# A change to a kernel

A Trainium2 kernel in Tile. Each change is traced through the code before it is run; then its result is given, and at the end why.

## The inputs

From the reference program:

~~~python
D_MODEL = 1024
BATCH = 1
SEQ = 512
DEPTH = 2
GRID_W = 64
CTX_LEN = 256
N_EVEN = (DEPTH + 1) // 2
N_ODD = DEPTH // 2
EPS = 1e-6
NEG_INF = -1e30
N_MOD = 6
ROPE_THETA = 10000.0
ROT_AXIS = 32
A_HEADS = 4
A_HD = 64
A_VD = 2 * A_HD
A_QK = A_HEADS * 2 * A_HD
A_V = A_HEADS * A_VD
Q_BLOCK = 128
B_HEADS = 4
B_DK = 128
B_DV = 128
B_W = B_HEADS * B_DV
B_CONV = 4
B_CHUNK = 64
C_WIDTH = 512
C_BLOCKS = 8
C_BD = C_WIDTH // C_BLOCKS
C_CONV = 4
C_POW = 8.0
D_HEADS = 8
D_KV = 2
D_GROUP = D_HEADS // D_KV
D_HD = 64
WINDOW = 128
D_BLOCK = 128
FFN = 2816
FFN_CONV = 3
EVEN_SPLIT = (A_QK, A_QK, A_V, 3 * B_W, B_W, 2 * B_HEADS, 2 * B_HEADS)
EVEN_IN = sum(EVEN_SPLIT)
EVEN_OUT = A_V + B_W
ODD_SPLIT = (C_WIDTH, C_WIDTH, D_HEADS * D_HD, D_KV * D_HD, D_KV * D_HD)
ODD_IN = sum(ODD_SPLIT)
ODD_OUT = C_WIDTH + D_HEADS * D_HD
kernel_name = 'hybrid_diffusion_prefix_backbone'
~~~

The reference program's inputs, by name, type and shape:

~~~text
x: float32 [1, 512, 1024]
c: float32 [1, 1024]
ctx: float32 [1, 256, 1024]
c_ctx: float32 [1024]
w_ada: float32 [2, 1024, 6144]
b_ada: float32 [2, 6144]
norm_mix: float32 [2, 1024]
norm_ffn: float32 [2, 1024]
ffn_w_up: float32 [2, 1024, 5632]
ffn_conv: float32 [2, 3, 5632]
ffn_w_down: float32 [2, 2816, 1024]
final_norm: float32 [1024]
ev_w_in: float32 [1, 1024, 3600]
ev_w_out: float32 [1, 1024, 1024]
diff_lambda: float32 [1, 4, 64]
diff_subln: float32 [1, 128]
gdn_conv: float32 [1, 4, 1536]
gdn_a_log: float32 [1, 2, 4]
gdn_dt_bias: float32 [1, 2, 4]
gdn_norm: float32 [1, 128]
od_w_in: float32 [1, 1024, 1792]
od_w_out: float32 [1, 1024, 1024]
lru_conv: float32 [1, 4, 512]
lru_conv_b: float32 [1, 512]
lru_wa: float32 [1, 2, 8, 64, 64]
lru_ba: float32 [1, 2, 512]
lru_wx: float32 [1, 2, 8, 64, 64]
lru_bx: float32 [1, 2, 512]
lru_lambda: float32 [1, 2, 512]
swa_sink: float32 [1, 8]
~~~

## The kernel

This version passes the check below. Parts that the changes do not touch are left out, as marked.

~~~python
import math
from contextlib import ExitStack, contextmanager
import numpy as np
import concourse.bass as bass
import concourse.tile as tile
from concourse import mybir
F32 = mybir.dt.float32
F32R = mybir.dt.float32r
BF16 = mybir.dt.bfloat16
AF = mybir.ActivationFunctionType
ALU = mybir.AluOpType
AX = mybir.AxisListType
PSUM = bass.MemoryType.PSUM
DRAM = bass.MemoryType.DRAM
P = 128
D = 1024
KT = D // P
NC = 256
NL = 512
T = NC + NL
NCH = T // P
FFN = 2816
NH = FFN // P
EPS = 1e-6
NEG = -1e30
BIG = 1024
C0 = NC
L0C = 2 * NC
_SM = {}
_NSM = 0
def _reg(name, n):
    global _NSM
    _SM[name] = (_NSM, n)
    _NSM += n
# ... lines 35 to 40 left out
_CN = {}
_NCN = 0
def _regc(name, n):
    global _NCN
    _CN[name] = (_NCN, n)
    _NCN += n
for _n, _w in (("ident", 128), ("trif", 128), ("trir", 128), ("jrev", 128), ("mbf", 128), ("mbr", 128), ("xinit", 256),
               ("cos", 512), ("sin", 512), ("eps", 1), ("lnq", 1), ("lnk", 1), ("ones", 128)):
    _regc(_n, _w)
def _consts():
    c = np.zeros((P, _NCN), np.float32)
    def put(n, v):
        o, w = _CN[n]
        c[:, o:o + w] = v
# ... lines 55 to 68 left out
    col = np.tile(np.arange(64, dtype=np.float32), NL // 64)
# ... lines 70 to 78 left out
    put("sin", sin)
    put("eps", EPS)
    put("lnq", -0.5 * math.log(128.0) - math.log(2.0))
    put("lnk", -math.log(2.0))
    put("ones", 1.0)
    return c
GROUPS0 = (4, 4, 4, 4, 3, 3)
GROUPS1 = GROUPS0
L1ORD = (4, 5, 6, 7, 0, 1, 2, 3, 8)
SEGS0 = ((NC, T), (0, NC))
SEGS1 = ((NC, NC + 256), (NC + 256, T))
def _mt(w, cols):
    n = len(cols) // P
    a = np.asarray(w)[:, cols]
    k = a.shape[0] // P
    return np.ascontiguousarray(a.reshape(k, P, n, P).transpose(2, 1, 0, 3))
def _fm(v):
    v = np.asarray(v).reshape(-1, P)
    return v.T
# ... lines 98 to 103 left out
    def put(n, v):
        o, w = _SM[n]
        sm[:, o:o + w] = v
# ... lines 107 to 161 left out
    def __init__(self, t):
        self.t = t
    def __getitem__(self, i):
        return self.t[i[0], i[1].start - NC:i[1].stop - NC]
class Norm:
    def __init__(self, k, xs, alloc):
        self.k, self.nc, self.xs, self.alloc = k, k.nc, xs, alloc
        self.acc = alloc([P, T], F32, "acc")
        self.r = k.slot([P, T], F32, "rstd", k.sp)
    def add(self, m, seg=(0, T)):
        nc, a = self.nc, slice(*seg)
        if m == 0:
            nc.scalar.activation(self.acc[:, a], self.xs[0][:, a], AF.Square)
            return
        self.sq = self.alloc([P, T], F32, "sq")
        nc.scalar.activation(self.sq[:, a], self.xs[m][:, a], AF.Square)
        if m < KT - 1:
            nc.vector.tensor_tensor(self.acc[:, a], self.acc[:, a], self.sq[:, a], op=ALU.add)
    def finish(self, ps, seg=(0, T)):
        nc, (a, b) = self.nc, seg
        for i, j in ((NC, T), (0, NC)):
            i, j = max(i, a), min(j, b)
            if i < j:
                nc.tensor.matmul(ps[:, 256 + i:256 + j], self.k.c("ones"), self.acc[:, i:j], start=True, stop=False)
                nc.tensor.matmul(ps[:, 256 + i:256 + j], self.k.c("ones"), self.sq[:, i:j], start=False, stop=True)
        self.k.rstd_from(ps[:, 256 + a:256 + b], b - a, 1.0 / D, self.r[:, a:b])
        return self.r
class K:
    def __init__(self, ctx, tc, ap, out, dbg=None):
        self.tc, self.nc, self.ap, self.out = tc, tc.nc, ap, out
        self.dbg = dbg or {}
        self.ctx = ctx
        self.n = 0
        self.nw = 0
        self.lopool = LOPOOL
        self.whx = None
        nc = self.nc
        self.cp = ctx.enter_context(tc.tile_pool(name="cp", bufs=1))
        self.wr = ctx.enter_context(tc.tile_pool(name="wr", bufs=WRAW))
        self.sp = ctx.enter_context(tc.tile_pool(name="sp", bufs=SLOTS))
        self.whl = ctx.enter_context(tc.tile_pool(name="whl", bufs=WHL))
        self.cur = self.sp
        self.smt = self.cp.tile([P, _NSM], F32, name="smt")
        self.cst = self.cp.tile([P, _NCN], F32, name="cst")
        nc.sync.dma_start(self.smt, ap["sm"])
        nc.sync.dma_start(self.cst, ap["cst"])
    def nm(self, s):
        self.n += 1
        return f"{s}_{self.n}"
    def sm(self, name, i=None, n=1):
        o, w = _SM[name]
        return self.smt[:, o:o + w] if i is None else self.smt[:, o + i:o + i + n]
    def c(self, name):
        o, w = _CN[name]
        return self.cst[:, o:o + w]
    def slot(self, shape, dt=F32, nm="s", pool=None, **kw):
        return (pool or self.cur).tile(shape, dt, tag="s", name=self.nm(nm), **kw)
    @contextmanager
    def slots(self, nm, n):
        with self.tc.tile_pool(name=nm, bufs=n, reuse_waits="tile") as p:
            old, self.cur = self.cur, p
            yield p
            self.cur = old
    def small(self, n, nm="t"):
        return self.cp.tile([P, n], F32, name=self.nm(nm))
    def big(self, nm="big", tag="big"):
        return self.pp.tile([P, BIG], F32, tag=tag, bufs=self.pcfg[tag], name=self.nm(nm))
    def sml(self, nm="sml", tag="sml"):
        return self.pp.tile([P, 512], F32, tag=tag, bufs=self.pcfg[tag], name=self.nm(nm))
    def gs(self, nm="gs"):
        return self.sml(nm, "gs")
    @contextmanager
    def psum(self, nm, **cfg):
        with self.tc.tile_pool(name=nm, bufs=1, space=PSUM, reuse_waits="tile") as pp:
            old = getattr(self, "pp", None), getattr(self, "pcfg", None)
            self.pp, self.pcfg = pp, cfg
            yield
            self.pp, self.pcfg = old
    @contextmanager
    def third(self):
        with self.tc.tile_pool(name=self.nm("whx"), bufs=2, reuse_waits="tile") as self.whx:
            yield
        self.whx = None
    def dump(self, name, t):
        if name in self.dbg:
            self.nc.sync.dma_start(self.dbg[name], t)
    def wload(self, src, nk, w=P):
        nc = self.nc
        raw = self.wr.tile([P, nk, w], F32, tag="raw", bufs=WRAW, name=self.nm("raw"))
        nc.sync.dma_start(raw, src)
        step = 4 * P // w if w >= P else nk
        his, los = [], []
        for a in range(0, nk, step):
            b = min(a + step, nk)
            self.nw += 1
            pool, n = (self.whx, 2) if self.whx and self.nw % 6 >= 4 else (self.whl, WHL)
            hi = pool.tile([P, b - a, w], F32R, tag="hi", bufs=n, name=self.nm("hi"))
            lo = pool.tile([P, b - a, w], F32R, tag="lo", bufs=n, name=self.nm("lo"))
            nc.scalar.activation(hi, raw[:, a:b], AF.Copy)
            eng = nc.gpsimd if self.lopool and self.nw % self.lopool == 0 else nc.vector
            eng.tensor_tensor(lo, raw[:, a:b], hi.bitcast(F32), op=ALU.subtract)
            his += [hi[:, i, :] for i in range(b - a)]
            los += [lo[:, i, :] for i in range(b - a)]
        return his, los
    def mm3(self, W, xs, segs):
        nc = self.nc
        hi, lo = W
        last = len(xs) - 1
        for n, (xh, xl) in enumerate(xs):
            for ps, a, b in segs:
                nc.tensor.matmul(ps, hi[n], xh[:, a:b], start=n == 0, stop=False)
                nc.tensor.matmul(ps, hi[n], xl[:, a:b], start=False, stop=False)
            for ps, a, b in segs:
                nc.tensor.matmul(ps, lo[n], xh[:, a:b], start=False, stop=n == last)
    def mm3_joint(self, Ws, pss, xs, segs):
        nc = self.nc
        last = len(xs) - 1
        for a, b in segs:
            for n, (xh, xl) in enumerate(xs):
                for (hi, lo), ps in zip(Ws, pss):
                    o = ps[:, 256 + a:256 + b]
                    nc.tensor.matmul(o, hi[n], xh[:, a:b], start=n == 0, stop=False)
                    nc.tensor.matmul(o, lo[n], xh[:, a:b], start=False, stop=False)
                    nc.tensor.matmul(o, hi[n], xl[:, a:b], start=False, stop=n == last)
    def proj_joint(self, srcs, u, segs, nm="pj", tag="big"):
        Ws = [self.wload(src, KT) for src in srcs]
        pss = [self.big(nm, tag) for _ in srcs]
        self.mm3_joint(Ws, pss, u, segs)
        return pss
    def segs(self, ps, lat=True, cx=True):
        r = []
        if lat:
            r.append((ps[:, 512:1024], NC, T))
        if cx:
            r.append((ps[:, 256:512], 0, NC))
        return r
    def split(self, y, w=T, pool=None, hpool=None, **kw):
        nc = self.nc
        h = self.slot([P, T], F32R, "h", pool or hpool, **kw)
        l = self.slot([P, T], F32R, "l", pool, **kw)
        a = T - w
        nc.scalar.activation(h[:, a:T], y, AF.Copy)
        nc.vector.tensor_tensor(l[:, a:T], y, h[:, a:T].bitcast(F32), op=ALU.subtract)
        return h, l
    def rstd_from(self, ps_ap, w, scale, out, lnbias=None):
        nc = self.nc
        nc.scalar.activation(out, ps_ap, AF.Ln, bias=self.c("eps"), scale=scale)
        if lnbias is None:
            nc.scalar.activation(out, out, AF.Exp, scale=-0.5)
        else:
            nc.scalar.activation(out, out, AF.Exp, scale=-0.5, bias=lnbias)
        return out
    def modulate(self, xs, A, B, r, segs=SEGS0, us=None, vp=None):
        nc = self.nc
        for a, b in segs:
            st = 0 if a >= NC else 1
            for kt in range(KT):
                h, l = us[kt][0][:, a:b], us[kt][1][:, a:b]
                if vp is None:
                    v = self.slot([P, b - a], F32, "v")
                else:
                    v = vp.tile([P, NL], F32, tag="v", name=self.nm("v"), bufs=NV)[:, 0:b - a]
                Bk = B[st][:, kt:kt + 1]
                nc.vector.scalar_tensor_tensor(v, xs[kt][:, a:b], A[st][:, kt:kt + 1], r[:, a:b], op0=ALU.mult, op1=ALU.mult)
                nc.scalar.activation(h, v, AF.Identity, bias=Bk)
                nc.vector.scalar_tensor_tensor(l, v, Bk, h.bitcast(F32), op0=ALU.add, op1=ALU.subtract)
        return us
    def useg(self, pool):
        return [(self.slot([P, T], F32R, "uh", pool), self.slot([P, T], F32R, "ul", pool)) for _ in range(KT)]
    def conv(self, ps, taps, pl, y, lat_only=False, bias=None, main=None):
        nc = self.nc
        k = len(taps)
        m = pl if main is None else main
        a0 = NC if lat_only else 0
        if bias is None:
            nc.scalar.activation(y[:, a0:T], ps[:, 256 + a0:1024], AF.Copy, scale=taps[m])
        else:
            nc.scalar.activation(y[:, a0:T], ps[:, 256 + a0:1024], AF.Identity, scale=taps[m], bias=bias)
        regs = ((NC, T),) if lat_only else ((0, NC), (NC, T))
        for i in range(k):
            s = i - pl
            if i == m:
                continue
            for a, b in regs:
                o0, o1 = max(a, a - s), min(b, b - s)
                nc.vector.scalar_tensor_tensor(y[:, o0:o1], ps[:, 256 + o0 + s:256 + o1 + s], taps[i], y[:, o0:o1],
                                               op0=ALU.mult, op1=ALU.add)
    def log1p_exp_neg_abs(self, x, n, nm):
# ... lines 350 to 355 left out
        nc.vector.tensor_scalar(q, e, 2.0, None, op0=ALU.add)
        nc.vector.reciprocal(q, q)
        nc.vector.tensor_tensor(z, e, q, op=ALU.mult)
        nc.vector.tensor_tensor(z2, z, z, op=ALU.mult)
# ... lines 360 to 365 left out
    def softplus(self, x, n, nm):
        nc = self.nc
        q = self.log1p_exp_neg_abs(x, n, nm)
        nc.vector.scalar_tensor_tensor(q, x, 0.0, q, op0=ALU.max, op1=ALU.add)
        return q
    def ada_init(self):
        nc = self.nc
        self.sv = self.small(16, "sv")
        nc.scalar.activation(self.sv, self.sm("c"), AF.Tanh, scale=0.5)
        nc.vector.scalar_tensor_tensor(self.sv, self.sv, 1.0, self.sm("c"), op0=ALU.add, op1=ALU.mult)
        nc.vector.tensor_scalar(self.sv, self.sv, 0.5, None, op0=ALU.mult)
        nl = self.small(8, "nl")
        nc.vector.tensor_scalar(nl, self.sm("llam"), -1.0, None, op0=ALU.mult)
        sp = self.softplus(nl, 8, "spl")
        self.Aneg = self.small(8, "Aneg")
        nc.vector.tensor_scalar(self.Aneg, sp, -4.0, None, op0=ALU.mult)
        self.Apos = self.small(8, "Apos")
        nc.vector.tensor_scalar(self.Apos, sp, 4.0, None, op0=ALU.mult)
        self.hb = self.small(16, "hb")
        o0 = _SM["lba"][0]
        nc.vector.tensor_scalar(self.hb, self.smt[:, o0:o0 + 16], 0.5, None, op0=ALU.mult)
        self.mod = [[self.small(48, f"mod{l}{s}") for s in range(2)] for l in range(2)]
    def ada0(self, j, tag="sml"):
        nc = self.nc
        ps = self.sml("adaps", tag)
        for half in range(4):
            raw = self.wr.tile([P, 2, 512], F32, tag="raw", bufs=WRAW, name=self.nm("adaw"))
            nc.sync.dma_start(raw, self.ap["ada0"][j][:, half * 2:half * 2 + 2, :])
            for k in range(2):
                kt = half * 2 + k
                nc.tensor.matmul(ps[0:2, :], self.sv[:, 2 * kt:2 * kt + 2], raw[:, k, :], start=kt == 0, stop=kt == KT - 1)
        rows = self.cp.tile([2, 512], F32, tag="rows", name=self.nm("rows"), bufs=1)
        nc.scalar.activation(rows, ps[0:2, :], AF.Copy)
        p2 = ps
        for f in range(4):
            nc.tensor.matmul(p2[:, 2 * f:2 * f + 2], rows[:, f * P:(f + 1) * P], self.c("ident")[0:2, 0:2], start=True, stop=True)
        v = p2[:, 0:8].rearrange("p (f s) -> p s f", s=2)
        for s in range(2):
            nc.vector.tensor_tensor(self.mod[0][s][:, 4 * j:4 * j + 4], v[:, s, :], self.sm("b_ada0", 4 * j, 4), op=ALU.add)
    def srow_init(self, pool, silu=True):
        nc = self.nc
        t = pool.tile([P, 3, D], F32, tag="srow", name=self.nm("srow"), bufs=1)
        self.srow, self.junk = t[:, 0:2, :], t[:, 2, :]
        nc.sync.dma_start(self.srow.rearrange("p s d -> p (s d)"), self.ap["crow"].to_broadcast([P, 2 * D]))
        if silu:
            nc.scalar.activation(self.srow, self.srow, AF.Silu)
        else:
            for s in range(2):
                nc.scalar.activation(self.junk, self.srow[:, s, :], AF.Tanh, scale=0.5)
                nc.vector.tensor_scalar(self.srow[:, s, :], self.srow[:, s, :], 0.5, None, op0=ALU.mult)
                nc.vector.scalar_tensor_tensor(self.srow[:, s, :], self.junk, 1.0, self.srow[:, s, :], op0=ALU.add, op1=ALU.mult)
    def ada_vec(self, src, l, j, streams, pool, raw=None):
        nc = self.nc
        raw = raw or self.wr.tile([P, D], F32, tag="raw", bufs=WRAW, name=self.nm("ada1w"))
        nc.sync.dma_start(raw, src)
        junk = self.junk
        col = lambda s: self.mod[l][s][:, j:j + 1]
        if pool:
            nc.gpsimd.tensor_tensor(junk, raw, self.srow[:, 0, :], op=ALU.mult)
            nc.scalar.activation(junk, junk, AF.Copy, accum_out=col(0))
        elif streams == 2:
            nc.vector.scalar_tensor_tensor(junk, raw, 1.0, self.srow[:, 0, :], op0=ALU.mult, op1=ALU.mult, accum_out=col(0))
        if streams == 2 or not pool:
            i = streams - 1
            nc.vector.scalar_tensor_tensor(raw, raw, 1.0, self.srow[:, i, :], op0=ALU.mult, op1=ALU.mult, accum_out=col(i))
    def ada0_next(self, n):
        for _ in range(n):
            j = self.a0next
            self.ada_vec(self.ap["ada0t"][j - 16], 0, j, 2, True)
            self.a0next += 1
    def ada_bias(self, l, j0, j1, streams=2):
        for s in range(streams):
            m = self.mod[l][s][:, j0:j1]
            self.nc.vector.tensor_tensor(m, m, self.sm(f"b_ada{l}", j0, j1 - j0), op=ALU.add)
    def AB(self, l, m, g, streams=2):
        nc = self.nc
        A, B = [], []
        for s in range(streams):
            a = self.small(8, "A")
            nc.vector.scalar_tensor_tensor(a, self.mod[l][s][:, 8 * (m + 1):8 * (m + 2)], 1.0, self.sm(g), op0=ALU.add, op1=ALU.mult)
            A.append(a)
            B.append(self.mod[l][s][:, 8 * m:8 * (m + 1)])
        return A, B
    def loadx(self, pool=None):
        xs = []
        for kt in range(KT):
            x = self.slot([P, T], F32, "x", pool)
            self.nc.sync.dma_start(x, self.ap["xT"][:, kt, :])
            xs.append(x)
        return xs
    def resid(self, xs, m, ps, segs, l, mi):
        nc = self.nc
        for a, b in segs:
            nc.vector.scalar_tensor_tensor(xs[m][:, a:b], ps[:, 256 + a:256 + b],
                                           self.mod[l][0 if a >= NC else 1][:, 8 * mi + m:8 * mi + m + 1],
                                           xs[m][:, a:b], op0=ALU.mult, op1=ALU.add)
    def headnorm(self, os, nrm, gain, extra=None):
# ... lines 463 to 471 left out
        f = nrm.rearrange("p h t -> p (h t)")
        self.rstd_from(f, n * T, 1.0 / P, f)
        for i, o in enumerate(os):
            nc.vector.scalar_tensor_tensor(o, o, gain, nrm[:, i, :], op0=ALU.mult, op1=ALU.mult)
            if extra is not None:
                nc.gpsimd.tensor_tensor(o, o, extra[i], op=ALU.mult)
    def lam_prep(self):
        nc = self.nc
# ... lines 480 to 491 left out
        self.sg = self.small(1, "sg")
        nc.vector.tensor_scalar(self.sg, self.sm("subln"), 1.0 - lam_init, None, op0=ALU.mult)
    def attn_head(self, h, qk, Vh, o, pool, ae):
        nc = self.nc
        ident = self.c("ident")
        for (t0, nt, k1) in ((2, 2, T), (4, 2, T), (0, 2, NC)):
            nkt = k1 // P
            wts = [pool.tile([P, 3, 256], F32, tag="wT", name=self.nm("wT"), bufs=NWT) for _ in range((nkt + 2) // 3)]
            for qi in range(nt):
                qt = t0 + qi
                es = []
                st = pool.tile([P, 6], F32, tag="st", name=self.nm("st"), bufs=8)
                for m in range(2):
# ... lines 505 to 513 left out
                    e = ae.tile([P, T], F32, tag="e", name=self.nm("e"), bufs=NE)
# ... lines 515 to 531 left out
    def gdn_scalars(self, ps):
# ... lines 533 to 558 left out
        G = self.small(48, "Gt")
# ... lines 560 to 578 left out
        self.gdr = self.dp.tile([48, P], F32, name="gdr")
        nc.sync.dma_start(self.gdr, gt)
    def col(self, t, n):
        d, h = n // 4, n % 4
        i = 8 * self.cs[d] + 4 * d + h
        return t[:, i:i + 1]
    def grow(self, dst):
        for d in range(2):
            i = 8 * self.cs[d] + 4 * d
            self.nc.sync.dma_start(dst[:, 4 * d:4 * d + 4, :], self.gdr[i:i + 4, :].unsqueeze(0).to_broadcast([P, 4, P]))
    def chunk(self, d):
        c = self.cs[d]
        return slice(c * P, c * P + P)
    def loc(self, t, d):
        v = t[:, :, self.chunk(d)]
        return v if d == 0 else v[:, :, ::-1]
    def gdn_init(self):
        nc, gp = self.nc, self.gp
        self.S = [gp.tile([P, 4, P], F32, name=f"S{d}") for d in range(2)]
        self.XT = gp.tile([P, 8, P], F32, name="XT")
        self.X64 = gp.tile([64, 8, 64], F32, name="X64")
        nc.gpsimd.memset(self.XT.rearrange("p n t -> p (n t)"), 0.0)
        nc.gpsimd.memset(self.X64.rearrange("p n t -> p (n t)"), 0.0)
    def gdn_prep(self, s):
# ... lines 603 to 605 left out
        A = gp.tile([P, 8, P], F32, tag="A", name=self.nm("A"), bufs=2)
        self.grow(A)
        kr = gp.tile([P, 4, P], F32, tag="kr", name=self.nm("kr"), bufs=2)
# ... lines 609 to 613 left out
        LT = gp.tile([P, 8, P], F32, tag="LT", name=self.nm("LT"), bufs=2)
# ... lines 615 to 620 left out
        LTd = gp.tile([P, 8, 32], F32, tag="LTd", name=self.nm("LTd"), bufs=1)
# ... lines 622 to 633 left out
    def gdn_inv(self, s):
        nc, gp = self.nc, self.gp
        LTd = self.Ll.pop(s)
        Ll = gp.tile([P, 32, 32], F32, tag="Ll", name=self.nm("Ll"), bufs=1)
        nc.vector.transpose(Ll, LTd.rearrange("p n i -> p i n").unsqueeze(3).to_broadcast([P, 32, 8, 4]))
        nc.vector.memset(Ll.rearrange("p a b -> p (a b)")[:, 0:1024:33], 1.0)
        Xl = gp.tile([P, 8, 32], F32, tag="Xl", name=self.nm("Xl"), bufs=1)
        nc.gpsimd.tensor_copy(Xl.rearrange("p a b -> p (a b)"), self.c("xinit"))
        pr = gp.tile([P, 8, 32], F32, tag="pr", name=self.nm("pr"), bufs=1)
# ... lines 643 to 647 left out
        Xd = gp.tile([P, 8, 32], F32, tag="Xd", name=self.nm("Xd"), bufs=2)
        nc.vector.transpose(Xd.rearrange("p n (a g) -> p a n g", g=4), Xl)
        XTd = gp.tile([P, 8, 32], F32, tag="XTd", name=self.nm("XTd"), bufs=2)
        nc.vector.transpose(XTd, Xd)
        self.U[s] += (Xd, XTd)
    def gdn_merge(self, s):
# ... lines 654 to 663 left out
        Y = gp.tile([P, 8, 32], F32, tag="Y", name=self.nm("Y"), bufs=1)
# ... lines 665 to 683 left out
        Y2 = gp.tile([P, 8, 64], F32, tag="Y2", name=self.nm("Y2"), bufs=1)
# ... lines 685 to 692 left out
    def gdn_step(self, s):
        nc, gp = self.nc, self.gp
        self.cs, A, kr = self.U.pop(s)[:3]
        v = gp.tile([P, 2, 512], F32, tag="v", name=self.nm("v"), bufs=1)
# ... lines 697 to 701 left out
        B = gp.tile([P, 8, P], F32, tag="B", name=self.nm("B"), bufs=1)
        kd = gp.tile([P, 8, P], F32, tag="kd", name=self.nm("kd"), bufs=1)
# ... lines 704 to 729 left out
        for d in range(2):
# ... lines 731 to 733 left out
            vn[d] = gp.tile([P, 4, P], F32, tag="vn", name=self.nm("vn"), bufs=2)
# ... lines 735 to 758 left out
    def proj(self, src, u, lat=True, cx=True, nm="pj", tag="big", segs=None):
        W = self.wload(src, KT)
        ps = self.big(nm, tag)
        self.mm3(W, u, self.segs(ps, lat, cx) if segs is None else [(ps[:, 256 + a:256 + b], a, b) for a, b in segs])
        return ps
    def tanh_silu2(self, y, out=None):
        nc = self.nc
        th = self.slot([P, T], F32, "th")
        nc.scalar.activation(th, y, AF.Tanh, scale=0.5)
        nc.vector.scalar_tensor_tensor(y if out is None else out, th, 1.0, y, op0=ALU.add, op1=ALU.mult)
    def gdn_proj(self, j, u):
        nc = self.nc
        gconv = self.sm("gconv")
        ps = self.proj(self.ap["w0"][j], u)
        y = self.slot([P, T], F32, "cv")
        self.conv(ps, [gconv[:, 4 * j + i:4 * j + i + 1] for i in range(4)], 2, y)
        self.tanh_silu2(y)
        return y
# ... lines 777 to 792 left out
    def gdn_v(self, h, u):
        nc = self.nc
        y = self.gdn_proj(8 + h, u)
        for g in range(2):
            pt = self.sml("vT")
            for i in range(3):
                c = 3 * g + i
                nc.tensor.transpose(pt[:, i * P:i * P + P], y[:, c * P:c * P + P], self.c("ident"))
            if g == 0:
                o = self.slot([P, NCH, P], F32, "vst")
            nc.scalar.activation(o[:, 3 * g:3 * g + 3, :], pt[:, 0:384].rearrange("p (a b) -> p a b", a=3), AF.Copy, scale=0.5)
        nc.sync.dma_start(self.vdr[:, :, h * P:h * P + P].rearrange("c t d -> t c d"), o)
    def rope(self, q, tmp, off=NC):
        nc = self.nc
        lat = q[:, off:off + NL]
        nc.vector.stream_shuffle(tmp, lat, mask=[i + 16 if i < 16 else i - 16 for i in range(32)])
        nc.gpsimd.tensor_tensor(tmp, tmp, self.c("sin"), op=ALU.mult)
        nc.vector.tensor_tensor(lat, lat, self.c("cos"), op=ALU.mult)
        nc.vector.tensor_tensor(lat, lat, tmp, op=ALU.add)
    def halves(self, x, st, l, moves):
        nc = self.nc
        rows = (slice(0, 64), slice(64, P))
        for i, (me, other) in enumerate((rows, rows[::-1])):
            nc.scalar.activation(st[i][me], x[me], AF.Copy)
            nc.gpsimd.tensor_tensor(l[me], x[me], st[i][me].bitcast(F32), op=ALU.subtract)
            dst, src = moves[i]
            nc.gpsimd.dma_start(dst[other], src[me])
    def attn_qk(self, i, u):
        nc = self.nc
        ps = self.proj(self.ap["w0"][12 + i], u)
        l = self.slot([P, T], F32R, "aq")
        t = l.bitcast(F32)
        nc.scalar.activation(t, ps[:, 256:1024], AF.Copy, scale=0.125 if i < 4 else 1.0)
        h = self.slot([P, T], F32R, "ah")
        self.rope(t, h.bitcast(F32)[:, 0:NL])
        nc.scalar.activation(h, t, AF.Copy)
        nc.gpsimd.tensor_tensor(l, t, h.bitcast(F32), op=ALU.subtract)
        nc.sync.dma_start(self.qdr[i, 0], h.bitcast(F32))
        nc.sync.dma_start(self.qdr[i, 1], t)
    def attn_load(self, h, at):
        nc = self.nc
# ... lines 834 to 836 left out
        for a, b in (((q, 0, up), (q, 1, up)), ((k, 0, up), (k, 0, up)), ((q, 1, dn), (q, 0, dn)), ((k, 0, dn), (k, 0, dn))):
            t = at.tile([P, T], F32R, tag="qk", name=self.nm("qk"), bufs=NQK)
            for o, (d, i, rows) in zip((up, dn), (a, b)):
                nc.gpsimd.dma_start(t[o], d[i, rows])
            r.append(t)
        t = at.tile([P, T], F32R, tag="qk", name=self.nm("qk"), bufs=NQK)
        nc.gpsimd.dma_start(t, k[1])
        return r + [t]
    def attn_v(self, h, u):
        nc = self.nc
        ps = self.proj(self.ap["w0v"][h], u)
# ... lines 848 to 857 left out
    def ynorm(self, os, gain, at, pool, extra=None, **kw):
        nrm = at.tile([P, 2, T], F32, tag="nrm", name=self.nm("nrm"), bufs=1)
        self.headnorm(os, nrm, gain, extra)
        return [self.split(o, pool=pool, **kw) for o in os]
    def layer0_mixer(self):
        nc, tc = self.nc, self.tc
        w0 = self.ap["w0"]
        with ExitStack() as es:
            self.dp = es.enter_context(tc.tile_pool(name="dram", bufs=1, space=DRAM))
            self.vdr = self.dp.tile([NCH, P, 512], F32, name="vdr")
            self.qdr = self.dp.tile([8, 2, P, T], F32, name="qdr")
            ga = es.enter_context(tc.tile_pool(name="ga", bufs=1, reuse_waits="tile"))
            with self.psum("ps0", big=2, sml=PSML, gs=4 - PSML):
                with self.slots("p1", 20):
                    xs = self.loadx()
                    nb = Norm(self, xs, self.slot)
                    for m in range(KT):
                        nb.add(m)
                    r = nb.finish(self.big("rms"))
                    for j in (2, 3, 0, 1):
                        self.ada0(j, "gs")
                    A, B = self.AB(0, 0, "nm0")
                    u = self.modulate(xs, A, B, r, us=self.useg(self.sp))
                with tc.tile_pool(name="gp", bufs=1, reuse_waits="tile") as self.gp:
                    self.qT = self.gp.tile([P, 4, T], F32, name="qT")
                    self.kT = self.gp.tile([P, 4, T], F32, name="kT")
                    psab = self.big("ab")
                    self.mm3(self.wload(self.ap["w0ab"], KT, 16), u, [(psab[0:16, 512:1024], NC, T), (psab[0:16, 256:512], 0, NC)])
                    self.gdn_scalars(psab)
# ... lines 887 to 898 left out
                    for j in range(16, 40):
                        raw = self.gp.tile([P, D], F32, tag=("v", "B", "kd")[j % 3], name=self.nm("adaw"), bufs=1)
                        self.ada_vec(self.ap["ada0t"][j - 16], 0, j, 2, True, raw)
                    self.a0next = 40
                    self.ada_bias(0, 16, 40)
                    self.O = ga.tile([P, 4, T], F32, tag="srow", name="O", bufs=1)
# ... lines 905 to 914 left out
                    V = [self.attn_v(h, u) for h in range(4)]
            with self.psum("ps1", big=3, sml=2), tc.tile_pool(name="at", bufs=1, reuse_waits="tile") as at, \
                    tc.tile_pool(name="ae", bufs=1, reuse_waits="tile") as ae:
                oa = []
                yt = lambda tag, n, pool=at: pool.tile([P, T], F32, tag=tag, name=self.nm(tag), bufs=n)
                yt2 = lambda tag: at.tile([P, 2, T], F32, tag=tag, name=self.nm(tag), bufs=1)
                hg = self.small(1, "hg")
                nc.vector.tensor_scalar(hg, self.sm("gnorm"), 0.5, None, op0=ALU.mult)
                for h in range(4):
                    qk = self.attn_load(h, at)
                    o = yt("oa", 2)
                    self.attn_head(h, qk, V[h], o, at, ae)
                    oa.append(o)
                    if h == OH:
                        for i in (0, 2):
                            self.headnorm([self.O[:, i + k, :] for k in range(2)], yt2("nrm"), hg)
                    for j in GATES[h]:
                        ps = self.proj(w0[20 + j], u)
                        gt = self.slot([P, T], F32, "gt")
                        nc.scalar.activation(gt, ps[:, 256:1024], AF.Tanh, scale=0.5)
                        nc.vector.scalar_tensor_tensor(gt, gt, 1.0, ps[:, 256:1024], op0=ALU.add, op1=ALU.mult)
                        nc.gpsimd.tensor_tensor(self.O[:, j, :], self.O[:, j, :], gt, op=ALU.mult)
                    if h == 1:
                        ya = self.ynorm(oa[:2], self.sg, at, ae, bufs=4)
                    if h == 2:
                        ya += [self.split(self.O[:, i, :], pool=self.sp) for i in range(4)]
                ya += self.ynorm(oa[2:], self.sg, at, self.sp)
                xs = self.loadx(self.sp)
                nb = Norm(self, xs, lambda sh, dt, nm: yt("e", NE, ae))
                for seg in SEGS0:
                    for m in range(KT):
                        ps = self.proj(self.ap["w0o"][m], ya, nm="wo", segs=[seg])
                        self.resid(xs, m, ps, [seg], l=0, mi=2)
                        nb.add(m, seg)
                    r = nb.finish(self.big("rms"), seg)
        return xs, r
    def ffn(self, l, xs, r, lat_only):
        with self.psum(f"psf{l}", big=4), ExitStack() as self.ctx2:
            return self.ffn_body(l, xs, r, lat_only)
    def ffn_body(self, l, xs, r, lat_only):
        nc = self.nc
        A, B = self.AB(l, 3, f"nf{l}", streams=1 if lat_only else 2)
        sg = SEGS1 if lat_only else SEGS0
        vp = self.ctx2.enter_context(self.tc.tile_pool(name=f"vp{l}", bufs=1, reuse_waits="tile"))
        if lat_only:
            up = self.ctx2.enter_context(self.tc.tile_pool(name="u1", bufs=1, reuse_waits="tile"))
            us = [tuple(Lat(up.tile([P, NL], F32R, name=f"u1{i}{kt}")) for i in range(2)) for kt in range(KT)]
        else:
            us = self.useg(self.ctx2.enter_context(self.tc.tile_pool(name="u0", bufs=2 * KT, reuse_waits="tile")))
        self.cur = self.ctx2.enter_context(self.tc.tile_pool(name=f"sf{l}", bufs=SFF, reuse_waits="tile"))
        u = self.modulate(xs, A, B, r, sg, us, vp)
        fc = self.sm(f"fconv{l}")
        a0 = NC if lat_only else 0
        groups = GROUPS1 if lat_only else GROUPS0
        starts = [sum(groups[:i]) for i in range(len(groups))]
        def down(gi, hs, segs, nb=None):
            g0, gn = starts[gi], groups[gi]
            for m in range(KT):
                W = self.wload(self.ap[f"wd{l}"][m][:, g0:g0 + gn, :], gn)
                ps = self.big("dn")
                self.mm3(W, hs, [(ps[:, 256 + a:256 + b], a, b) for a, b in segs])
                self.resid(xs, m, ps, segs, l, 5)
                if nb is not None:
                    nb.add(m, segs[0])
        if lat_only:
            self.ctx2.enter_context(self.third())
        self.fp = self.ctx2.enter_context(self.tc.tile_pool(name=f"fp{l}", bufs=1))
# ... lines 982 to 984 left out
        for gi, gn in enumerate(groups):
            hs = []
            for j in range(starts[gi], starts[gi] + gn):
                yy = []
                srcs = [self.ap[f"wu{l}"][2 * j + part] for part in range(2)]
                if j == 0:
                    pss = self.proj_joint(srcs, u, sg)
                for part in range(2):
                    ps = pss[part] if j == 0 else self.proj(srcs[part], u, True, not lat_only)
                    y = self.fp.tile([P, T], F32, tag="y", name=self.nm("y"), bufs=NY)
                    o = (j * 2 + part) * 3
                    self.conv(ps, [fc[:, o + i:o + i + 1] for i in range(3)], 1, y, lat_only)
                    yy.append(y)
                nc.scalar.activation(yy[0][:, a0:T], yy[0][:, a0:T], AF.Silu)
                nc.vector.tensor_tensor(yy[1][:, a0:T], yy[0][:, a0:T], yy[1][:, a0:T], op=ALU.mult)
                hs.append(self.split(yy[1][:, a0:T], T - a0, hpool=self.sp))
                if l == 0 and AD0 <= j < AD0 + 4:
                    self.ada0_next(2)
                    if j == AD0 + 3:
                        self.ada_bias(0, 40, 48)
                if l == 0:
                    while self.a1next < 48 * (j + 1 - AD1) // (NH - AD1):
                        i = self.a1next
                        self.ada_vec(self.ap["ada1"][i], 1, i, 2 if i < 16 else 1, i % 2 == 1)
                        self.a1next += 1
            if prev is not None:
                down(*prev, ((NC, T),) if lat_only else SEGS0)
            prev = (gi, hs)
        nb = Norm(self, xs, self.slot)
        for seg in sg:
            down(*prev, [seg], nb)
            r = nb.finish(self.big("rms"), seg)
        return r
    def layer1_mixer(self, xs, r):
        with self.slots("sl1", SL1) as self.ul1, self.psum("psl1", pj=2, sc=1, pt=1, po=1):
            return self.layer1_body(xs, r)
    def lru(self, ct, u):
        nc, lp = self.nc, self.lp
        lw = lp.tile([P, 4, P], F32, tag="lw", name=self.nm("lw"), bufs=2)
        nc.sync.dma_start(lw, self.ap["lw"][ct])
        lc = self.sm("lconv")
        ps = self.proj(self.ap["w1"][ct], u, tag="pj")
        xc = self.slot([P, T], F32, "xc")
        self.conv(ps, [lc[:, 4 * ct + i:4 * ct + i + 1] for i in range(4)], 2, xc, bias=self.sm("lconvb", ct))
        aa, zz, ww = [], [], []
        for d in range(2):
            ts = []
            for gi in range(2):
                ps = self.big("lg", "pj")
                wt = lw[:, gi * 2 + d, :]
                nc.tensor.matmul(ps[:, 512:1024], wt, xc[:, NC:T], start=True, stop=True)
                nc.tensor.matmul(ps[:, 256:512], wt, xc[:, 0:NC], start=True, stop=True)
                t = self.slot([P, T], F32, "lt")
                hb = self.hb[:, 8 * gi + 4 * d + ct:8 * gi + 4 * d + ct + 1]
                nc.scalar.activation(t, ps[:, 256:1024], AF.Tanh, scale=0.5, bias=hb)
                ts.append(t)
            an, apos = self.Aneg[:, 4 * d + ct:4 * d + ct + 1], self.Apos[:, 4 * d + ct:4 * d + ct + 1]
            a = self.slot([P, T], F32, "la")
            nc.scalar.activation(a, ts[0], AF.Exp, scale=an, bias=an)
            nc.scalar.activation(ts[0], ts[0], AF.Tanh, scale=apos, bias=apos)
            z = self.slot([P, T], F32, "lz")
            nc.gpsimd.tensor_tensor(z, a, a, op=ALU.mult)
            nc.vector.scalar_tensor_tensor(z, z, 1.0, ts[0], op0=ALU.add, op1=ALU.mult)
            nc.vector.scalar_tensor_tensor(ts[1], ts[1], 1.0, xc, op0=ALU.add, op1=ALU.mult)
            aa.append(a)
            zz.append(z)
            ww.append(ts[1])
        for z in zz:
            nc.scalar.activation(z, z, AF.Sqrt, scale=0.25)
        rv = lambda t, i, j: t[:, i:j][:, ::-1]
        for d in range(2):
            a, z, h = aa[d], zz[d], ww[d]
            nc.gpsimd.tensor_tensor(z, z, h, op=ALU.mult)
            if d == 0:
                nc.vector.tensor_tensor_scan(h, a, z, 0.0, op0=ALU.mult, op1=ALU.add)
            else:
                nc.vector.tensor_tensor_scan(rv(h, 0, NC), rv(a, 0, NC), rv(z, 0, NC), 0.0, op0=ALU.mult, op1=ALU.add)
                nc.vector.tensor_tensor_scan(rv(h, NC, T), rv(a, NC, T), rv(z, NC, T), h[:, 0:1], op0=ALU.mult, op1=ALU.add)
        y = self.slot([P, NL], F32, "hl")
        nc.vector.tensor_tensor(y, ww[0][:, NC:T], ww[1][:, NC:T], op=ALU.add)
        ps = self.proj(self.ap["w1"][10 + ct], u, cx=False, tag="pj")
        x = self.slot([P, NL], F32, "gx")
# ... lines 1067 to 1069 left out
        nc.vector.tensor_scalar(t, t, 0.044715, 1.0, op0=ALU.mult, op1=ALU.add)
        nc.gpsimd.tensor_tensor(t, t, x, op=ALU.mult)
        nc.scalar.activation(t, t, AF.Tanh, scale=math.sqrt(2.0 / math.pi))
        nc.vector.scalar_tensor_tensor(t, t, 1.0, x, op0=ALU.add, op1=ALU.mult)
        nc.vector.scalar_tensor_tensor(y, t, 0.5, y, op0=ALU.mult, op1=ALU.mult)
        return y
    def swa_block(self, i, qs, kk, V):
        nc, lp = self.nc, self.lp
        kst, kl = kk
        lo, hi = max(i - 1, 0), min(i + 2, 4)
        nloc = (hi - lo) * P
# ... lines 1081 to 1083 left out
        for kv in range(2):
            ks = slice(64 * kv, 64 * kv + 64)
            pT = [lp.tile([P, 512], F32, tag="pT1", name=self.nm("pT1"), bufs=7) for _ in range(nkt)]
            for g in range(4):
# ... lines 1088 to 1091 left out
                for o, a, b in cols:
                    nc.tensor.matmul(ps[:, o:o + b - a], lq, kst[kv][:, a:b], start=True, stop=False)
                for o, a, b in cols:
                    nc.tensor.matmul(ps[:, o:o + b - a], lq[ks], kl[ks, a:b], start=False, stop=o == 256)
                ms = [j for j in range(lo, hi) if j != i]
                for j in ms:
# ... lines 1098 to 1100 left out
                st = lp.tile([P, 3], F32, tag="st1", name=self.nm("st1"), bufs=8)
                nc.vector.reduce_max(st[:, 0:1], ps[:, 256:257 + nk], axis=AX.X, negate=True)
                e = lp.tile([P, 641], F32, tag="e1", name=self.nm("e1"), bufs=2)
                nc.scalar.activation(e[:, 0:nk + 1], ps[:, 256:257 + nk], AF.Exp, bias=st[:, 0:1], accum_out=st[:, 1:2])
                nc.vector.reciprocal(st[:, 2:3], st[:, 1:2])
                nc.vector.tensor_scalar(e[:, 0:nk], e[:, 0:nk], st[:, 2:3], None, op0=ALU.mult)
                for g0 in range(0, nkt, 4):
                    gn = min(4, nkt - g0)
# ... lines 1109 to 1111 left out
                    for j in range(gn):
                        nc.scalar.activation(pT[g0 + j][:, g * P:g * P + P], pt[:, j * P:j * P + P], AF.Copy)
            for kt in range(nkt):
                vt = kt if kt < 2 else 2 + lo + kt - 2
                nc.tensor.matmul(po[ks, :], V[:, vt, ks], pT[kt], start=kt == 0, stop=kt == nkt - 1)
        h, l = (q[:, :, i * P:i * P + P] for q in qs)
        po = po.rearrange("p (g t) -> p g t", g=4)
        nc.scalar.activation(h, po, AF.Copy)
        nc.vector.tensor_tensor(l, po, h.bitcast(F32), op=ALU.subtract)
    def out1(self, xs, m, k, ys, segs):
        W = self.wload(self.ap["w1o"][m][:, k:k + 4, :], 4)
        ps = self.big("wo1", "pj")
        self.mm3(W, ys, [(ps[:, 256 + a:256 + b], a, b) for a, b in segs])
        self.resid(xs, m, ps, segs, l=1, mi=2)
    def layer1_body(self, xs, r):
        nc, tc = self.nc, self.tc
        A, B = self.AB(1, 0, "nm1")
        self.cur = self.sp
        w1 = self.ap["w1"]
        with tc.tile_pool(name="l1", bufs=1, reuse_waits="tile") as lp:
            self.lp = lp
            self.mk = lp.tile([P, 3, P], BF16, name="mk")
            for i, nme in enumerate(("ident", "mbf", "mbr")):
                nc.gpsimd.tensor_copy(self.mk[:, i, :], self.c(nme))
            u = self.modulate(xs, A, B, r, us=self.useg(self.ul1))
            V = self.slot([P, NCH, P], F32, "V1")
            ps, psv = self.proj_joint([w1[4], w1[5]], u, SEGS0, tag="pj")
            kk = self.slot([P, T], F32, "kk")
            nc.scalar.activation(kk, ps[:, 256:1024], AF.Copy)
            self.rope(kk, self.slot([P, NL], F32, "rt"))
            kst, kl = [self.slot([P, T], F32R, "k1", self.ul1) for i in range(2)], self.slot([P, T], F32R, "k1l", self.ul1)
            self.halves(kk, kst, kl, [(kst[0], kst[0]), (kst[1], kst[1])])
            ps = psv
            vT = self.slot([P, T], F32, "vT")
            nc.scalar.activation(vT, ps[:, 256:1024], AF.Copy)
            for g in range(2):
                pt = self.sml("vT1", "pt")
# ... lines 1149 to 1152 left out
            qs = [lp.tile([P, 4, NL], F32R, name=f"q1{i}") for i in range(2)]
            for ct in range(4):
                ps = self.proj(w1[6 + ct], u, cx=False, tag="pj")
                t = self.slot([P, NL], F32, "q1")
                nc.scalar.activation(t, ps[:, 512:1024], AF.Copy, scale=0.125)
                self.rope(t, self.slot([P, NL], F32, "rt"), 0)
                qst = [q[:, ct, :] for q in qs]
# ... lines 1160 to 1162 left out
            for op in L1ORD:
# ... lines 1164 to 1167 left out
                elif op >= 4:
                    self.swa_block(op - 4, qs, (kst, kl), V)
                else:
                    ys.append(self.split(self.lru(op, u), NL))
            nb = Norm(self, xs, self.slot)
            for seg in SEGS1:
                for m in range(KT):
                    self.out1(xs, m, 0, ys, [seg])
                    nb.add(m, seg)
                r = nb.finish(self.big("rms", "pj"), seg)
            return r
    def run(self):
        nc = self.nc
        self.ada_init()
        xs, r = self.layer0_mixer()
        self.a1next = 0
        r = self.ffn(0, xs, r, False)
        self.dump("x2", xs[0])
        self.ada_bias(1, 0, 16)
        self.ada_bias(1, 16, 48, 1)
        r = self.layer1_mixer(xs, r)
        r = self.ffn(1, xs, r, True)
        self.cur = self.sp
        for a, b in SEGS1:
            for kt in range(KT):
                y = self.slot([P, 256], F32, "fo")
                nc.vector.scalar_tensor_tensor(y, xs[kt][:, a:b], self.sm("fin", kt), r[:, a:b], op0=ALU.mult, op1=ALU.mult)
                nc.sync.dma_start(self.out[:, kt, a - NC:b - NC], y)
SLOTS = 22
NV = 2
AD0 = 1
AD1 = 4
OH = 0
GATES = ((0, 1), (2, 3), (), ())
NQK = 7
NE = 5
NWT = 3
ADAN = 3
PSML = 1
LOPOOL = 3
SFF = 7
SL1 = 19
NY = 4
WRAW = 3
WHL = 4
def build(tc, ap, out, dbg=None):
    with ExitStack() as ctx:
        K(ctx, tc, ap, out, dbg).run()
def kernel(**inputs):
    import concourse.bacc as _bacc
    from concourse.bass_utils import run_bass_kernel_spmd as _run
    arrays = {f"in_{k}": v for k, v in pack(inputs).items()}
    nc = _bacc.Bacc("TRN2", target_bir_lowering=False, num_devices=1)
    ap = {k[3:]: nc.dram_tensor(k, v.shape, mybir.dt.from_np(v.dtype), kind="ExternalInput").ap() for k, v in arrays.items()}
    out = nc.dram_tensor("out_0_dram", (P, KT, NL), F32, kind="ExternalOutput").ap()
    with tile.TileContext(nc) as tc:
        build(tc, ap, out)
    r = _run(nc, [arrays], core_ids=[0])
    got = np.asarray(r.results[0]["out_0_dram"])
    return np.ascontiguousarray(got.transpose(2, 1, 0).reshape(1, NL, D))
~~~

## The check

Each version is built for the chip and then run in the instruction-level simulator with its race detector on. The run must end, and the outputs must be finite and agree with the reference within bounds. A version can fail by a data race, a semaphore race, a deadlock, NaN or inf, wrong values, a read of memory that it has not written, or a refusal by the build. The simulator fills memory that was never written with NaN and refuses most reads of bytes that still belong to an earlier tile. Tile gives a tile its slot at its first write; tiles of one tag take their slots in the order in which the code first writes them, while other ready work may be reordered; a deadlock over slots is found when the kernel is built.

## Change 1, to the kernel above

~~~diff
--- before.py
+++ after.py
@@ -83,7 +83,7 @@
     put("ones", 1.0)
     return c
 GROUPS0 = (4, 4, 4, 4, 3, 3)
-GROUPS1 = GROUPS0
+GROUPS1 = (4, 4, 4, 3, 3, 4)
 L1ORD = (4, 5, 6, 7, 0, 1, 2, 3, 8)
 SEGS0 = ((NC, T), (0, NC))
 SEGS1 = ((NC, NC + 256), (NC + 256, T))
@@ -184,7 +184,8 @@
             if i < j:
                 nc.tensor.matmul(ps[:, 256 + i:256 + j], self.k.c("ones"), self.acc[:, i:j], start=True, stop=False)
                 nc.tensor.matmul(ps[:, 256 + i:256 + j], self.k.c("ones"), self.sq[:, i:j], start=False, stop=True)
-        self.k.rstd_from(ps[:, 256 + a:256 + b], b - a, 1.0 / D, self.r[:, a:b])
+        nc.scalar.activation(self.r[:, a:b], ps[:, 256 + a:256 + b], AF.Sqrt, bias=self.k.c("eps"), scale=1.0 / D)
+        nc.vector.reciprocal(self.r[:, a:b], self.r[:, a:b])
         return self.r
 class K:
     def __init__(self, ctx, tc, ap, out, dbg=None):
@@ -196,6 +197,7 @@
         self.lopool = LOPOOL
         self.whx = None
         nc = self.nc
+        self.aq = nc.sync
         self.cp = ctx.enter_context(tc.tile_pool(name="cp", bufs=1))
         self.wr = ctx.enter_context(tc.tile_pool(name="wr", bufs=WRAW))
         self.sp = ctx.enter_context(tc.tile_pool(name="sp", bufs=SLOTS))
@@ -311,7 +313,7 @@
         else:
             nc.scalar.activation(out, out, AF.Exp, scale=-0.5, bias=lnbias)
         return out
-    def modulate(self, xs, A, B, r, segs=SEGS0, us=None, vp=None):
+    def modulate(self, xs, A, B, r, segs=SEGS0, us=None, vp=None, mp=()):
         nc = self.nc
         for a, b in segs:
             st = 0 if a >= NC else 1
@@ -321,8 +323,14 @@
                     v = self.slot([P, b - a], F32, "v")
                 else:
                     v = vp.tile([P, NL], F32, tag="v", name=self.nm("v"), bufs=NV)[:, 0:b - a]
-                Bk = B[st][:, kt:kt + 1]
-                nc.vector.scalar_tensor_tensor(v, xs[kt][:, a:b], A[st][:, kt:kt + 1], r[:, a:b], op0=ALU.mult, op1=ALU.mult)
+                Ak, Bk = A[st][:, kt:kt + 1], B[st][:, kt:kt + 1]
+                if kt in mp:
+                    nc.gpsimd.tensor_tensor(v, xs[kt][:, a:b], r[:, a:b], op=ALU.mult)
+                    nc.scalar.activation(v, v, AF.Identity, bias=Bk, scale=Ak)
+                    nc.scalar.activation(h, v, AF.Copy)
+                    nc.gpsimd.tensor_tensor(l, v, h.bitcast(F32), op=ALU.subtract)
+                    continue
+                nc.vector.scalar_tensor_tensor(v, xs[kt][:, a:b], Ak, r[:, a:b], op0=ALU.mult, op1=ALU.mult)
                 nc.scalar.activation(h, v, AF.Identity, bias=Bk)
                 nc.vector.scalar_tensor_tensor(l, v, Bk, h.bitcast(F32), op0=ALU.add, op1=ALU.subtract)
         return us
@@ -417,7 +425,7 @@
     def ada_vec(self, src, l, j, streams, pool, raw=None):
         nc = self.nc
         raw = raw or self.wr.tile([P, D], F32, tag="raw", bufs=WRAW, name=self.nm("ada1w"))
-        nc.sync.dma_start(raw, src)
+        self.aq.dma_start(raw, src)
         junk = self.junk
         col = lambda s: self.mod[l][s][:, j:j + 1]
         if pool:
@@ -877,7 +885,7 @@
                     for j in (2, 3, 0, 1):
                         self.ada0(j, "gs")
                     A, B = self.AB(0, 0, "nm0")
-                    u = self.modulate(xs, A, B, r, us=self.useg(self.sp))
+                    u = self.modulate(xs, A, B, r, us=self.useg(self.sp), mp=MPOOL[0])
                 with tc.tile_pool(name="gp", bufs=1, reuse_waits="tile") as self.gp:
                     self.qT = self.gp.tile([P, 4, T], F32, name="qT")
                     self.kT = self.gp.tile([P, 4, T], F32, name="kT")
@@ -962,7 +970,7 @@
         else:
             us = self.useg(self.ctx2.enter_context(self.tc.tile_pool(name="u0", bufs=2 * KT, reuse_waits="tile")))
         self.cur = self.ctx2.enter_context(self.tc.tile_pool(name=f"sf{l}", bufs=SFF, reuse_waits="tile"))
-        u = self.modulate(xs, A, B, r, sg, us, vp)
+        u = self.modulate(xs, A, B, r, sg, us, vp, MPOOL[2 * l + 1])
         fc = self.sm(f"fconv{l}")
         a0 = NC if lat_only else 0
         groups = GROUPS1 if lat_only else GROUPS0
@@ -998,9 +1006,9 @@
                 nc.scalar.activation(yy[0][:, a0:T], yy[0][:, a0:T], AF.Silu)
                 nc.vector.tensor_tensor(yy[1][:, a0:T], yy[0][:, a0:T], yy[1][:, a0:T], op=ALU.mult)
                 hs.append(self.split(yy[1][:, a0:T], T - a0, hpool=self.sp))
-                if l == 0 and AD0 <= j < AD0 + 4:
-                    self.ada0_next(2)
-                    if j == AD0 + 3:
+                if l == 0 and AD0 <= j < AD0 + 8 // ADS:
+                    self.ada0_next(ADS)
+                    if j == AD0 + 8 // ADS - 1:
                         self.ada_bias(0, 40, 48)
                 if l == 0:
                     while self.a1next < 48 * (j + 1 - AD1) // (NH - AD1):
@@ -1026,7 +1034,8 @@
         ps = self.proj(self.ap["w1"][ct], u, tag="pj")
         xc = self.slot([P, T], F32, "xc")
         self.conv(ps, [lc[:, 4 * ct + i:4 * ct + i + 1] for i in range(4)], 2, xc, bias=self.sm("lconvb", ct))
-        aa, zz, ww = [], [], []
+        aa, ww = [], []
+        zz = self.lp.tile([P, 2, T], F32, tag="lz", name=self.nm("lz"), bufs=1)
         for d in range(2):
             ts = []
             for gi in range(2):
@@ -1042,18 +1051,16 @@
             a = self.slot([P, T], F32, "la")
             nc.scalar.activation(a, ts[0], AF.Exp, scale=an, bias=an)
             nc.scalar.activation(ts[0], ts[0], AF.Tanh, scale=apos, bias=apos)
-            z = self.slot([P, T], F32, "lz")
+            z = zz[:, d, :]
             nc.gpsimd.tensor_tensor(z, a, a, op=ALU.mult)
             nc.vector.scalar_tensor_tensor(z, z, 1.0, ts[0], op0=ALU.add, op1=ALU.mult)
             nc.vector.scalar_tensor_tensor(ts[1], ts[1], 1.0, xc, op0=ALU.add, op1=ALU.mult)
             aa.append(a)
-            zz.append(z)
             ww.append(ts[1])
-        for z in zz:
-            nc.scalar.activation(z, z, AF.Sqrt, scale=0.25)
+        nc.scalar.activation(zz, zz, AF.Sqrt, scale=0.25)
         rv = lambda t, i, j: t[:, i:j][:, ::-1]
         for d in range(2):
-            a, z, h = aa[d], zz[d], ww[d]
+            a, z, h = aa[d], zz[:, d, :], ww[d]
             nc.gpsimd.tensor_tensor(z, z, h, op=ALU.mult)
             if d == 0:
                 nc.vector.tensor_tensor_scan(h, a, z, 0.0, op0=ALU.mult, op1=ALU.add)
@@ -1133,13 +1140,13 @@
             self.mk = lp.tile([P, 3, P], BF16, name="mk")
             for i, nme in enumerate(("ident", "mbf", "mbr")):
                 nc.gpsimd.tensor_copy(self.mk[:, i, :], self.c(nme))
-            u = self.modulate(xs, A, B, r, us=self.useg(self.ul1))
+            u = self.modulate(xs, A, B, r, us=self.useg(self.ul1), mp=MPOOL[2])
             V = self.slot([P, NCH, P], F32, "V1")
             ps, psv = self.proj_joint([w1[4], w1[5]], u, SEGS0, tag="pj")
             kk = self.slot([P, T], F32, "kk")
             nc.scalar.activation(kk, ps[:, 256:1024], AF.Copy)
             self.rope(kk, self.slot([P, NL], F32, "rt"))
-            kst, kl = [self.slot([P, T], F32R, "k1", self.ul1) for i in range(2)], self.slot([P, T], F32R, "k1l", self.ul1)
+            kst, kl = [self.slot([P, T], F32R, "k1") for i in range(2)], self.slot([P, T], F32R, "k1l")
             self.halves(kk, kst, kl, [(kst[0], kst[0]), (kst[1], kst[1])])
             ps = psv
             vT = self.slot([P, T], F32, "vT")
@@ -1179,8 +1186,10 @@
     def run(self):
         nc = self.nc
         self.ada_init()
+        self.aq = nc.scalar
         xs, r = self.layer0_mixer()
         self.a1next = 0
+        self.aq = nc.sync
         r = self.ffn(0, xs, r, False)
         self.dump("x2", xs[0])
         self.ada_bias(1, 0, 16)
@@ -1196,20 +1205,21 @@
 SLOTS = 22
 NV = 2
 AD0 = 1
-AD1 = 4
+AD1 = 7
 OH = 0
 GATES = ((0, 1), (2, 3), (), ())
 NQK = 7
 NE = 5
 NWT = 3
-ADAN = 3
+ADS = 2
 PSML = 1
 LOPOOL = 3
 SFF = 7
-SL1 = 19
+SL1 = 16
 NY = 4
 WRAW = 3
 WHL = 4
+MPOOL = ((2, 5), (2, 5), (2, 5), (2, 5))
 def build(tc, ap, out, dbg=None):
     with ExitStack() as ctx:
         K(ctx, tc, ap, out, dbg).run()
~~~

### Trace

1. The hunks, in diff order.
 - `GROUPS1` becomes `(4, 4, 4, 3, 3, 4)`. It touches the layer-1 FFN groups, the slices of `wd1`, and tag `s` of `sf1` and `sp`.
 - `Norm.finish`: `rstd_from` becomes ACT `Sqrt` plus VectorE `reciprocal`, on `self.r`.
 - `self.aq` is the issuing queue of `ada_vec`: scalar during layer 0, sync in the FFN.
 - `modulate` gets `mp`: for kt 2 and 5, GpSimd multiply, two ACT ops, GpSimd subtract.
 - Three `modulate` calls pass an `MPOOL` entry.
 - `ADS` replaces the literals in `ffn_body`, and `ADAN` is deleted.
 - `lru`: two `lz` slots of `sp` become one `lp` tile `[P, 2, T]`, bufs 1, with one `Sqrt` over it.
 - `kst` and `kl` move from `ul1` to `sp`; `SL1` goes from 19 to 16.
 - `AD1` goes from 4 to 7.

2. `GROUPS1`. The sum is 4+4+4+3+3+4 = 22 = `NH`. The starts are 0, 4, 8, 12, 15, 18, and the last slice is 18:22. The slice `[:, g0:g0 + gn, :]` and the hidden tiles `hs` follow the same tuple, so weight k meets hidden k. `mm3` takes `last` from `len(xs)`, so stop falls on the right tile.

3. Slots for those groups. `split(..., hpool=self.sp)` puts h in `sp` and l in `sf1`, which has `SFF = 7` slots. Groups 0 and 1 need 4+4 = 8 l tiles before `down(*prev)` is written in the code. Is that a cycle? The eighth l waits for a slot held by group 0. `down` of group 0 reads only group 0's `hs`, its own weights, PSUM, `xs` and `mod`, and writes no new `sf1` tile. The eighth up projection has already taken its weight tiles and can release them, and its PSUM is read by `conv` into `y` with no `sf1` slot. So `down` of group 0 is ready work and frees the slot. The later pairs need 4+4, 4+3, 3+3 and 3+4, none larger.

4. The end of that FFN. The last group now leaves 4 l tiles where it left 3. `Norm` takes `acc` and successive `sq` from `sf1`. When `down` of group 4 has run, its 3 slots are free: 4 + `acc` + two rotating `sq` = 7. One `sq` would be enough, since each is added into `acc` by VectorE; the m = 7 one is read by `finish`. In `sp`: 8 xs + 4 h + `rstd` = 13 of 22. No cycle.

5. `finish`. The old path gave exp(-0.5 ln(x/D + eps)); the new one gives 1/sqrt(x/D + eps), the same value. `bias=self.k.c("eps")` is `[P, 1]`, the scale is an immediate, the source is PSUM and the destination SBUF. Is `Sqrt` accurate enough? The Trainium skill's ScalarE page lists a loose generation budget for sqrt but a measured maximum of 58 ULP, against 165 for exp. The argument is at least eps, so it is positive. `reciprocal` is in place on the same columns, and Tile tracks the ACT write, the VectorE read and the later `modulate` reads. `self.r[:, a:b]` is written by segment; all callers cover the columns they then read, layer-1 segments reaching NC to T.

6. `aq`. It is set in `__init__` and reset in `run` before each phase. `ada_vec` in layer 0 issues from ACT, a queue that the Trainium skill's DMA page allows for plain copies. The load then sits in ACT's order with its wait for the `v`, `B` or `kd` slot. Could ACT stall on itself? The slot is freed by ops written earlier in the code: the GpSimd product, the ACT accumulate of an earlier j, and the VectorE product. All depend on earlier loads only, and Tile emits every engine's stream from one schedule. Closed.

7. `modulate`, kt = 2 of the first segment. GpSimd writes v = x·r, with all operands in SBUF. ACT makes v = A·v + B in place with `[P, 1]` pointers. ACT `Copy` rounds it into h, F32R. GpSimd writes l = v - h. The old branch gave h = round(v·A-form + B) and l = v + B - h: same values up to fp32 rounding. A GpSimd write to an F32R tile also occurs in `wload`. Do successive GpSimd ops cross cores? The subtract stays in each partition, and its inputs come from ACT with a tracked dependency. `v` is released after the subtract. With `NV = 2` in `vp`, kt+2 waits for a free `v` slot, and nothing behind it is needed first.

8. Argument places. `modulate(xs, A, B, r, sg, us, vp, MPOOL[2 * l + 1])` reaches `mp` as eighth positional after self; l = 0 gives entry 1, l = 1 gives entry 3. The `Lat` wrapper is indexed with `[:, a:b]`, as it expects. In layer 1's FFN `A` has one entry and `st` is 0 for both segments.

9. `ADS = 2`: 8 // 2 = 4, so j runs 1..4, two columns each, 40 to 47, and `ada_bias` follows at j = 4, as before. Is `ADAN` used in an omitted line? `self.a0next = 40` followed by exactly 8 columns leaves no room for another `ada0_next`, so the printed code shows no need of it; the omitted lines themselves cannot be checked.

10. `AD1 = 7`. At j = 0 the bound is 48·(-6)//15, negative, so the loop is skipped. At j = 7 it is 3; at j = 14, 25; at j = 21, 48. All 48 columns are written before `ada_bias(1, ...)`. Odd i takes the GpSimd branch; with two streams the VectorE op then adds column 1.

11. `lz`. `zz[:, d, :]` is fully written by GpSimd a·a for d = 0 and 1 before `Sqrt` over `[P, 2, 768]`. The scans read each half after the GpSimd multiply. The next ct's first write waits for the last scan of this ct, which needs nothing of the next ct. Space: 2·768·4 = 6144 B is added in `lp` while `ul1` loses 3·3072 = 9216 B.

12. `kst`, `kl`. `useg(self.ul1)` takes 8·2 = 16 tiles, exactly `SL1`. The three k tiles now live in `sp` until the last `swa_block`. Then `sp` holds xs 8, V 1, k 3 = 12, plus `kk`, `rt`, `vT` or `q1`: about 15 of 22. `L1ORD` runs 4..7 before 0..3, so k and V are dead or die without needing an `lru` tile. Peak in `lru` at ct = 3: xs 8 + ys 6 + `xc` 1 + ww[0] 1 + aa[0] 1 + two `lt` + `la` = 20. The old count with two `lz` was 22, which agrees with `SLOTS`. Then `hl`, `gx` and its temporary replace dead `la`. `halves` writes all partitions of `kst` and `kl`: each `me` half directly and the other by DMA. Omitted lines of `swa_block` and `layer1_body` are not judged.

13. Weighing. No fault was found. The riskiest new access is the longer life of `kst` and `kl` in the 22-slot `sp` pool; the order in `L1ORD` and the removal of the two `lz` slots close it, with 20 as the peak. Next is the 4-tile last group in `sf1`, which fits in 7. The forecast is a pass; the remaining risk lies in the omitted lines.

Verdict before the run: it passes the check (chance of passing: 86 in 100).

### Result

The version passed the check.

## Why change 1 passed

A near version read memory that it had not written, or went out of bounds:

~~~text
RuntimeError: Attempt to read data for sbuf tensor mod00_7_106 (id: 14) accessed memory that's uninitialized
~~~

From that version to this one:

~~~diff
--- before.py
+++ after.py
@@ -83,6 +83,6 @@
     put("ones", 1.0)
     return c
-GROUPS0 = (4,4,4,3,3,4)
-GROUPS1 = GROUPS0
+GROUPS0 = (4, 4, 4, 4, 3, 3)
+GROUPS1 = (4, 4, 4, 3, 3, 4)
 L1ORD = (4, 5, 6, 7, 0, 1, 2, 3, 8)
 SEGS0 = ((NC, T), (0, NC))
@@ -185,5 +185,6 @@
                 nc.tensor.matmul(ps[:, 256 + i:256 + j], self.k.c("ones"), self.acc[:, i:j], start=True, stop=False)
                 nc.tensor.matmul(ps[:, 256 + i:256 + j], self.k.c("ones"), self.sq[:, i:j], start=False, stop=True)
-        self.k.rstd_from(ps[:, 256 + a:256 + b], b - a, 1.0 / D, self.r[:, a:b])
+        nc.scalar.activation(self.r[:, a:b], ps[:, 256 + a:256 + b], AF.Sqrt, bias=self.k.c("eps"), scale=1.0 / D)
+        nc.vector.reciprocal(self.r[:, a:b], self.r[:, a:b])
         return self.r
 class K:
@@ -1205,5 +1206,5 @@
 NV = 2
 AD0 = 1
-AD1 = 4
+AD1 = 7
 OH = 0
 GATES = ((0, 1), (2, 3), (), ())
@@ -1211,5 +1212,5 @@
 NE = 5
 NWT = 3
-ADS = 1
+ADS = 2
 PSML = 1
 LOPOOL = 3
~~~

The easiest place to break was the order between the last `ada0_next` and the first `down` of layer 0. `down` calls `resid` with `mi = 5`, which reads `self.mod[l][0 if a >= NC else 1]` at columns 40 to 47. `GROUPS0` starts 4, 4 in both versions, so `down` of group 0 is written after j = 7.

With `ADS = 2` the test `AD0 <= j < AD0 + 8 // ADS` holds for j = 1 to 4, two columns each. All eight columns and `ada_bias(0, 40, 48)` are written by the end of j = 4, three hidden tiles before the first reader.

With `ADS = 1` the test holds for j = 1 to 8, one column each. After j = 7 only columns 40 to 46 exist, and none has its bias. Column 47 and the bias come at j = 8, behind `down` of group 0. Its m = 7 residual on segment `(NC, T)` reads column 47 of stream 0. The message names `mod00`, which is layer 0, stream 0; that the column is 47 is likely, since it prints none.

The rule comes from the code and the message: a read written ahead of its writer gets no dependency on it, and the simulator refuses most reads of unwritten bytes, this one included. `GROUPS0` and `AD1` do not explain it: the boundary after j = 7 is unchanged, and `AD1` paces layer 1's `mod`.

On a chip. No chip run of this version is shown, and a pass in the simulator leaves that open.

The trace in hindsight. The forecast was right. Step 9 comes nearest: its columns and j range recount correctly, but it never set j = 4 against the first `down` after j = 7, so the deciding margin was left unstated.

Step 6 is false in "the ACT accumulate of an earlier j" as a releaser of the slot: that op reads and writes `junk` and writes a column of `mod`, never `raw`; `raw` is used by the GpSimd product and the VectorE product. Step 12 is false in "`kst` and `kl`: each `me` half directly and the other by DMA": `kl` gets both halves from the GpSimd subtract, and only `kst` has DMA halves.

The pass settles the `ADAN` doubt of step 9 for the run path, and shows that the slots of steps 3 and 12 suffice, though not the exact counts, parts of which lay in left-out lines.

To carry over. When a constant paces work spread over a loop, work out the trip at which its last column and its bias are written, and compare it with the trip after which the first reader is written, here `down` of group 0 after j = 7.
